# A change to a kernel

A Trainium2 kernel in raw Bass. Each change is traced through the code before it is run; then its result is given, and at the end why.

## The inputs

From the reference program:

~~~python
D_MODEL = 1024
BATCH = 1
SEQ = 128
DEPTH = 2
DEC_BATCH = 1
DEC_SEQ = 256
PAST_LEN = 128
GRID_W = 64
N_EVEN = (DEPTH + 1) // 2
N_ODD = DEPTH // 2
CONV_DIM = 512
CONV_K = 3
POOL_WINDOWS = (2, 4, 8, 16)
N_POOL = 4
POOL_DIM = 512
POOL_GROUP = POOL_DIM // N_POOL
EVEN_IN = 3 * CONV_DIM + POOL_DIM
EVEN_MIX = CONV_DIM + POOL_DIM
N_HEADS = 8
QK_NOPE = 128
QK_ROPE = 64
QK_HEAD = QK_NOPE + QK_ROPE
V_DIM = 128
Q_RANK = 384
KV_RANK = 256
ROPE_THETA = 10000.0
Q_BLOCK = 128
FNET_GROUPS = 4
FNET_GROUP_DIM = 64
FNET_DIM = FNET_GROUPS * FNET_GROUP_DIM
ODD_IN = Q_RANK + KV_RANK + QK_ROPE + FNET_DIM
ODD_MIX = N_HEADS * V_DIM + FNET_DIM
D_FF = 2816
N_EXPERTS = 8
TOP_K = 2
D_FF_EXPERT = 1792
ALPHA = (2 * DEPTH) ** 0.25
BETA = (8 * DEPTH) ** -0.25
LN_EPS = 1e-5
RMS_EPS = 1e-6
kernel_name = "hybrid_diffusion_prefix_trunk_step"
~~~

The reference program's inputs, by name, type and shape:

~~~text
x_prompt: float32 [1, 128, 1024]
x_sample: float32 [1, 256, 1024]
cache_ckv: float32 [1, 1, 128, 256]
cache_kpe: float32 [1, 1, 128, 64]
c: float32 [1, 1024]
c_ctx: float32 [1024]
ada_w: float32 [2, 1024, 6144]
ada_b: float32 [2, 6144]
ln_g: float32 [2, 2, 1024]
ln_b: float32 [2, 2, 1024]
ev_w_in: float32 [1, 1024, 2048]
ev_conv_w: float32 [1, 3, 512]
ev_pool_w: float32 [1, 4, 128, 128]
ev_pool_scale: float32 [1, 512]
ev_w_out: float32 [1, 1024, 1024]
ffn_w_gate: float32 [1, 1024, 2816]
ffn_w_up: float32 [1, 1024, 2816]
ffn_w_down: float32 [1, 2816, 1024]
od_w_in: float32 [1, 1024, 960]
od_q_norm: float32 [1, 384]
od_kv_norm: float32 [1, 256]
od_w_q_b: float32 [1, 384, 1536]
od_w_kv_b: float32 [1, 256, 2048]
od_fnet_w: float32 [1, 256, 256]
od_w_out: float32 [1, 1280, 1024]
moe_router: float32 [1, 1024, 8]
moe_w_gate: float32 [1, 8, 1024, 1792]
moe_w_up: float32 [1, 8, 1024, 1792]
moe_w_down: float32 [1, 8, 1792, 1024]
~~~

## The kernel

This version passes the check below. Parts that the changes do not touch are left out, as marked.

~~~python
from collections import namedtuple
from contextlib import ExitStack
import numpy as np
import concourse.bass as bass
from concourse import mybir
F32 = mybir.dt.float32
F32R = mybir.dt.float32r
I32 = mybir.dt.int32
ALU = mybir.AluOpType
ACT = mybir.ActivationFunctionType
AX = mybir.AxisListType
P = 128
D = 1024
KD = D // P
SEQ, DEC, PAST = 128, 256, 128
TOK = SEQ + DEC
NG = TOK // P
# ... lines 18 to 36 left out
SLOT = 6144
PANEL = SLOT // KD
NPANEL = 6 * D // PANEL
UCOL = 256
UNITS_FF = FF // UCOL
# ... lines 42 to 52 stand in the diff
        self.blocks = {1: EB, 2: 4, 4: 2}[streams]
        self.first = {1: (0,), 2: (0, EB - 4), 4: (0, 2, 4, EB - 2)}[streams]
        self.width = self.blocks * P
        self.gate, self.up, self.turned, self.tokens, self.down = gate, up, turned, tokens, down
    def home(self, b):
        st = max(i for i, f in enumerate(self.first) if f <= b)
        return (b - self.first[st]) * P + st * self.n
# ... lines 60 to 67 left out
PASSES = (
# ... lines 69 to 75 left out
)
NS = len(PASSES)
# ... lines 78 to 85 stand in the diff
PASS_OF = of_rank(lambda p: p)
ROWS_OF = of_rank(lambda p: P if p == NS else sum(b.n for b in PASSES[p][1:] if b))
def columns(parts):
    at, out = 0, {}
# ... lines 90 to 140 left out
        at = 0
# ... lines 142 to 150 left out
        self.n, self.landed = 0, [0] * RING
    def take(self, dmas):
        n, at = self.n, self.n % RING
# ... lines 154 to 158 left out
        self.landed = [a + b for a, b in zip(self.landed, landed)]
class Ring:
    def __init__(self):
        self.landed, self.used, self.units = [0] * 4, [0] * 4, {}
    def unit(self, name, slot, dmas):
        before = self.used[slot]
# ... lines 165 to 169 left out
        self.eng, self.sem, self.n = eng, sem, 0
# ... lines 171 to 178 left out
    for name, at in ((("evin", 0), 3), (("ada", 3), 0), (("evin", 1), 1), (("ada", 4), 2), (("evin", 2), 3),
                     (("ada", 5), 0), (("evin", 3), 1), (("ada", 6), 2), (("ada", 7), 3)):
# ... lines 181 to 183 left out
    for n, at in ((8, 3), (9, 2)):
        r.unit(("ada", n), at, 1)
    before_ff = list(r.used)
    for name, at in ((("ada", 11), 3), (("odin", 0), 1), (("odin", 1), 2), (("ada", 12), 0), (("ada", 13), 0)):
# ... lines 188 to 190 left out
    for name, at in ((("odout", 0), 2), (("ada", 14), 0), (("odout", 1), 1), (("ada", 15), 3)):
# ... lines 192 to 200 left out
def build(nc, x_prompt, x_sample, cache_ckv, cache_kpe, c, c_ctx, ada_w, ada_b, ln_g, ln_b, ev_w_in, ev_conv_w,
# ... lines 202 to 205 left out
    with ctx:
        def sb(name, shape, dt=F32):
            return ctx.enter_context(nc.sbuf_tensor("sb_" + name, shape, dt))
        def sem(name):
            return ctx.enter_context(nc.semaphore(name))
# ... lines 211 to 213 left out
        WR = sb("ring", [P, 4, SLOT])
        ring_at = nc.sbuf_base - 4 * 4 * SLOT
# ... lines 216 to 220 left out
        ht_at = nc.sbuf_base - 4 * KD * TOK
# ... lines 222 to 230 left out
        COLS = sb("cols", [P, NROWS])
# ... lines 232 to 240 left out
        SCR = sb("scratch", [P, SCRATCH])
        scratch_at = nc.sbuf_base - 4 * SCRATCH
        PS = ctx.enter_context(nc.psum_tensor("ps", [P, 8, 512], F32))
# ... lines 244 to 246 left out
        ident = cst("ident")
# ... lines 248 to 254 left out
        ZW, UW = SEQ + DEC + 4, SEQ + DEC + 32
        UX, UB, Z, UP, ICNT, SA, SBB, CV, MIX, PW = carve(
            4 * TOK, 4 * TOK, 4 * ZW, 4 * UW, 4 * TOK, UW, UW, ZW, 8 * TOK, 4 * P)
        r4 = lambda a, n: a.rearrange("p (a n) -> p a n", a=n)
        UX, UB, Z, UP, ICNT, MIX, PW = (r4(a, n) for a, n in
# ... lines 260 to 265 left out
        HX = AS[:, :].rearrange("p (s k n) -> p s k n", s=2, k=KD)
        HOME = SCR[:, 2560:2560 + SLOT]
        (U, KDUP, CK, _, _, KPT, OC, FNW, GT, AT) = carve(
            NG * ODD_IN, 4 * P, KVR, 3 * TOK, 2 * 512, 512, ODD_ROWS.shape[1], 2 * FD, 2 * TOK, 4992)
# ... lines 270 to 275 left out
        QN, QP, RT, KT, VV, PB, PTB = (AT[:, int(a):int(b)] for a, b in zip(cut[:-1], cut[1:]))
        QN, KT, VV, PB, PTB = (r4(a, n) for a, n in ((QN, 2), (KT, 2), (VV, 4), (PB, 2), (PTB, 2)))
        pair_at = [ring_at + 4 * SLOT * PAIR_SLOT[b] for b in range(2)]
        PWS = [nc.alloc_sbuf_tensor_at(f"sb_pair_w{b}", [P, 2, PAIR_W], F32R, offset=pair_at[b]) for b in range(2)]
        QHI = nc.alloc_sbuf_tensor_at("sb_query_hi", [P, 3, TOK], F32R, offset=pair_at[0] + 8 * PAIR_W)
        CHI = nc.alloc_sbuf_tensor_at("sb_latent_hi", [P, 2, 512], F32R, offset=pair_at[1] + 8 * PAIR_W)
        qlo_at = NG * ODD_IN + 4 * P + KVR
        QLO = nc.alloc_sbuf_tensor_at("sb_query_lo", [P, 3, TOK], F32R, offset=scratch_at + 4 * qlo_at)
        CLO = nc.alloc_sbuf_tensor_at("sb_latent_lo", [P, 2, 512], F32R, offset=scratch_at + 4 * (qlo_at + 3 * TOK))
        odc = lambda name: OC[:, ODD[name][0]:ODD[name][0] + ODD[name][1]]
# ... lines 286 to 299 stand in the diff
        XEW = nc.alloc_sbuf_tensor_at("sb_whole_x", [P, D], F32, offset=ht_at + 16 * EW)
        EHW = [nc.alloc_sbuf_tensor_at(f"sb_whole_h{u}", [P, EW], F32, offset=turned_at[u][0]) for u in range(2)]
        second_h = {2: (lg_at + 2048, lg_at + 4096), 4: (lg_at + 2048, lg_at + 3072)}
        EHS2 = {st: [nc.alloc_sbuf_tensor_at(f"sb_second_h{st}{u}", [P, 1024 // st], F32, offset=second_h[st][u]) for u in range(2)]
                for st in (2, 4)}
        XES2 = nc.alloc_sbuf_tensor_at("sb_second_x", [P, 512], F32, offset=stg_at)
        XT2 = nc.alloc_sbuf_tensor_at("sb_second_rows", [P, D], F32, offset=lg_at + 4096)
        EH2 = nc.alloc_sbuf_tensor_at("sb_second_hidden", [P, 512], F32, offset=scratch_at + 4 * (9 * EW + D))
        PIDX = nc.alloc_sbuf_tensor_at("sb_static_rows", [P, 2, 16], I32, offset=scratch_at + 4 * 12960)
        YO2 = nc.alloc_sbuf_tensor_at("sb_second_out", [P, 512], F32, offset=scratch_at + 4 * 12992)
        assert 12992 + 512 <= SCRATCH
        HK = SCR[:, 8 * EW + D:8 * EW + D + NG * D].rearrange("p (g n) -> p g n", g=NG)
        PM = T[:, 0:TOK].rearrange("p (g n) -> p g n", g=NG)
        PM2 = T[:, TOK:2 * TOK].rearrange("p (g n) -> p g n", g=NG)
        YG = WR[:, 0, 0:NG * D].rearrange("p (g n) -> p g n", g=NG)
        OH = XT[:, 0:TOK]
        YV = SCR[:, 8 * EW + D:8 * EW + 3 * D].rearrange("p (v n) -> p v n", v=2)
        TW = MS[:, 700:700 + 3 * NE * NG].rearrange("p (e g c) -> p e g c", e=NE, g=NG)
        ROWW = MS[:, 780:786].rearrange("p (a c) -> p a c", a=3)
        ROWF, ROWG = MS[:, 500:516], MS[:, 516:532]
        landed = [sem(f"landed{s}") for s in range(4)]
        used = [sem(f"used{s}") for s in range(4)]
        names = """sc_pad cst_in rows_in x_in half_in home_in stored lnp_in pw_in icnt_in oddc_in cache_in kvn_in
            fnw_in rout_in out_done kv_out rows_t cols_ready sc_ready mm_a mm_b st_a st_b cols_t cols_done mt_ready
            xt_t ht_a ht_d u_ps u_act u_dve z_pad mix_conv pp_ready pm_ps mix_pool y_ps y_half var_ready sd_ready ln_x
            g_ps up_ps sil ff_h odi_ps odu ssq odn kd_ready odt_ps odt_a rot_ps kpt_ready latent_lo pair_hi pair_lo f1_ps fa f2_ps ft
            f3_ps gt pj_ps pj_a pj_d qrot_ps qp_ready s_ps nmax e_done p_ready pt_ps pt_ready o_ps o_ready
# ... lines 327 to 333 stand in the diff
         xt_t, ht_a, ht_d, u_ps, u_act, u_dve, z_pad, mix_conv, pp_ready, pm_ps, mix_pool, y_ps, y_half, var_ready, sd_ready,
         ln_x, g_ps, up_ps, sil, ff_h, odi_ps, odu, ssq, odn, kd_ready, odt_ps, odt_a, rot_ps, kpt_ready, latent_lo, pair_hi, pair_lo,
         f1_ps, fa, f2_ps, ft, f3_ps, gt, pj_ps, pj_a, pj_d, qrot_ps, qp_ready, s_ps, nmax, e_done, p_ready, pt_ps,
# ... lines 337 to 347 stand in the diff
        ff_n, ff_landed = pieces.n, list(pieces.landed)
        FF_UNIT_LANDED = [32 if (r - ff_n) % RING < 4 else 16 for r in range(RING)]
        pieces.skip(RING * (UNITS_FF - 1), [(UNITS_FF - 1) * v for v in FF_UNIT_LANDED])
        FF_LAST = pieces.take(1)
# ... lines 352 to 358 stand in the diff
                r = (first + c) % ESLOTS
                total[r] += 32 if kind == "g" else 16
# ... lines 361 to 366 stand in the diff
                return a * p + b
            j, k = p
            return j * a + (a * (NS + k) + b)
        def owner(p, c):
# ... lines 371 to 413 stand in the diff
            return sum(q < p for q in SECOND) if isinstance(p, int) else len(SECOND)
# ... lines 415 to 421 stand in the diff
            if second or p in WHOLE:
                eng.wait_ge(xe_hi, seen(p, 1 + second))
            else:
                eng.wait_ge(xe_done, split_seen(p, 1) + 1)
        def hidden_split(eng, p, u, second):
            if second or p in WHOLE:
                eng.wait_ge(eht_hi, units_seen(p, u, 1 + second))
            else:
                eng.wait_ge(eht_lo, split_seen(p, 2) + (u + 1))
# ... lines 431 to 433 left out
        def spread(p):
            return SPREAD[blocks_of(p)[0].streams]
        def turn_at(p, before):
            return KD + EB if before in WHOLE else KD + spread(before) + 4
        def streams(bank, b, cols, width):
# ... lines 439 to 460 left out
        def wait_unit(eng, name):
            sl, land, _ = ring.units[name]
# ... lines 463 to 476 left out
        def _(sp):
            def free(name):
                sl, _, before = ring.units[name]
# ... lines 480 to 488 left out
            def raw_free(n, more=0):
                if isinstance(n, int) and n < RING:
                    return
                sp.wait_ge(lo_done, n - (RING - 1) + more)
            def gate_up_piece(piece, gate, up, more=0):
                n, at, _ = piece
                raw_free(n, more)
                dst = RAW[:, at, :].rearrange("p (k n) -> p k n", k=2)
                sp.dma_start(dst[:, :, 0:UCOL], gate).then_inc(raw_in[at], 16)
                sp.dma_start(dst[:, :, UCOL:2 * UCOL], up).then_inc(raw_in[at], 16)
            def down_piece(piece, down, free=False):
                n, at, _ = piece
                if not free:
                    raw_free(n)
                sp.dma_start(RAW[:, at, :], down).then_inc(raw_in[at], 16)
# ... lines 504 to 506 left out
            def ff_gate_up(piece, u, c):
                cols = bass.ds(u * UCOL, UCOL)
                gate_up_piece(piece, fg[:, 2 * c:2 * c + 2, cols], fu[:, 2 * c:2 * c + 2, cols], more=int(c == 0))
# ... lines 510 to 521 stand in the diff
                one, rows, cols = bass.ds(e, 1), slice(k * P, (k + 1) * P), slice(u * EW, (u + 1) * EW)
                sp.dma_start(ERAW[:, r, 0:EW], moe_w_gate[0, one, rows, cols].rearrange("e p n -> p (e n)"))\
                    .then_inc(expert_in[r], 16)
                sp.dma_start(ERAW[:, r, EW:2 * EW], moe_w_up[0, one, rows, cols].rearrange("e p n -> p (e n)"))\
                    .then_inc(expert_in[r], 16)
            def expert_down(piece, e, f):
                r = piece.r
                expert_free(piece)
                sp.dma_start(ERAW[:, r, 0:D], moe_w_down[0, bass.ds(e, 1), f * P:(f + 1) * P, :].rearrange("e p n -> p (e n)"))\
                    .then_inc(expert_in[r], 16)
# ... lines 532 to 580 left out
            def pair(i):
                free(("pair", i))
                at, two = PAIR_SLOT[i % 2], slice(2 * i, 2 * i + 2)
                for k in range(3):
                    sp.dma_start(WR[:, at, 256 * k:256 * (k + 1)].rearrange("p (h c) -> p h c", h=2),
                                 qb[:, k, two, 0:NOPE]).then_inc(landed[at], 16)
                    sp.dma_start(WR[:, at, 768 + P * k:768 + P * (k + 1)].rearrange("p (h c) -> p h c", h=2),
                                 qb[:, k, two, NOPE:NOPE + ROPE]).then_inc(landed[at], 16)
                for k in range(2):
                    sp.dma_start(WR[:, at, 1152 + 256 * k:1408 + 256 * k].rearrange("p (h c) -> p h c", h=2),
                                 kvb[:, k, two, 0:NOPE]).then_inc(landed[at], 16)
                    sp.dma_start(WR[:, at, 1664 + 256 * k:1920 + 256 * k].rearrange("p (h c) -> p h c", h=2),
                                 kvb[:, k, two, NOPE:NOPE + VD]).then_inc(landed[at], 16)
# ... lines 594 to 601 left out
            ada(15)
            sp.wait_ge(used[0], ring.used[0])
# ... lines 604 to 611 stand in the diff
            for c in range(ESLOTS, 2 * KD):
                expert_gate_up(e_piece(0, c), 0, c // KD, c % KD)
# ... lines 614 to 630 left out
            more = more_items(sp)
# ... lines 632 to 650 left out
        def _(pool):
# ... lines 652 to 680 left out
            for g, win in enumerate(WINDOWS):
                pool.wait_ge(u_act, g + 1)
                src, width, step, bufs = UP[:, g, :], UW, 1, (SA, SBB)
# ... lines 684 to 784 left out
        def _(act):
# ... lines 786 to 832 left out
            for half in range(2):
                act.wait_ge(xt_t, 2 * NG)
                act.wait_ge(cols_done, MIXER_PANELS if half else HALF_PANELS)
                for b in range(4):
                    k = half * 4 + b
                    turned = PS[:, 3 * half + 1:3 * half + NG, b * P:(b + 1) * P]
# ... lines 839 to 855 left out
            def high(piece, used_up):
                n, at, land = piece
# ... lines 858 to 944 left out
            for i in range(NH // 2):
# ... lines 946 to 950 left out
                for cc in range(NC6 + 2):
# ... lines 952 to 959 left out
                    if cc >= 2:
# ... lines 961 to 963 left out
                        nc.scalar.copy(PTB[:, b % 2, 0:n], PS[:, 2 + b % 2, 0:n]).then_inc(pt_ready, 1)
# ... lines 965 to 969 left out
            for q in range(2 * NG):
                g, half = divmod(q, 2)
                act.wait_ge(hkt_ps, q + 1)
                nc.scalar.copy(HK[:, g, half * 512:(half + 1) * 512], PS[:, 1 + q, :]).then_inc(hk, 1)
            act.wait_ge(d_ready, 1)
            nc.scalar.activation(MS[:, 3:6], MS[:, 0:3], ACT.Exp).then_inc(ex_ready, 1)
            def expert_high(piece, kind):
                n, r = piece.n, piece.r
# ... lines 978 to 987 stand in the diff
                b, more_rows = blocks_of(p)
                act.wait_ge(disp_ps, seen(p, 1))
# ... lines 990 to 993 left out
                nc.scalar.copy(dst, two(6 if p == 0 else b.tokens[0])[:, 0:w]).then_inc(xe_hi, 1)
                if more_rows:
                    i, b = SECOND.index(p), more_rows
                    bank, col = b.tokens
                    act.wait_ge(disp_ps, seen(p, 2))
# ... lines 999 to 1030 stand in the diff
                    act.wait_ge(pick_sb, seen(p, 1))
                    scale = ROWG[:, p:p + 1]
                else:
                    act.wait_ge(pick_sb, nth(p, 1, len(SECOND) + 3))
                    scale = ROWW[:, 2, 1:2]
                nc.scalar.activation(YO[:, 0:w], two(b.down[0])[:, 0:w], ACT.Identity, scale=scale).then_inc(ysb, 1)
# ... lines 1037 to 1043 stand in the diff
            def expert_highs(p, lo, hi):
                for c in range(lo, hi):
                    expert_high(e_piece(p, c), FIRST_KINDS[c] if p == 0 else ITEM_KINDS[c])
            def pass_highs(p, before):
                turn = turn_at(p, before)
# ... lines 1049 to 1056 left out
                turn = min(ITEM_N, 2 * KD + EB + spread(p) + 4)
# ... lines 1058 to 1078 left out
            more = more_items(act)
# ... lines 1080 to 1087 left out
        def _(dve):
# ... lines 1089 to 1461 left out
            def expert_low(piece, kind):
                r = piece.r
                if piece.whole:
# ... lines 1465 to 1471 stand in the diff
                    expert_low(e_piece(p, c), FIRST_KINDS[c] if p == 0 else ITEM_KINDS[c])
            def row_of(ps, need, row, weight):
# ... lines 1474 to 1478 left out
            def picked(p):
                b, more_rows = blocks_of(p)
                ps, ps2 = pick_banks(p)
                if isinstance(p, int) and p < NS - 1:
                    row_of(ps, seen(p, 1), ROWF[:, p:p + 1], ROWG[:, p:p + 1])
                    target(b, ROWF[:, p:p + 1], PIDX[:, 1, p:p + 1])
                    V.tensor_copy(PIDX[:, 0, p:p + 1], ROWF[:, p:p + 1]).then_inc(pick_sb, 1)
                else:
                    dve.wait_ge(pick_ps, seen(p, 1))
# ... lines 1488 to 1583 left out
            def x_low(p):
                if p in WHOLE:
                    return
                b = blocks_of(p)[0]
                w = KD * b.n
# ... lines 1589 to 1608 stand in the diff
                b = blocks_of(p)[0]
                dve.wait_ge(eht_hi, units_seen(p, u, 1))
                bank = 6 if (p, u) == (0, 0) else b.turned[0]
                V.tensor_tensor(EHS[u][1][:, 0:b.width], two(bank)[:, 0:b.width], EHS[u][0][:, 0:b.width].bitcast(F32),
                                ALU.subtract).then_inc(eht_lo, 1)
            def pass_lows(p, before):
                after = p + 1 if isinstance(p, int) else (p[0], p[1] + 1)
                turn = turn_at(p, before)
                expert_lows(p, 0, 4)
# ... lines 1618 to 1630 stand in the diff
                x_low(after)
                expert_lows(p, turn, ITEM_N)
# ... lines 1633 to 1657 left out
            more = more_items(dve)
            per = 6
            base = ch.n
# ... lines 1661 to 1712 left out
        def _(pe):
            mm, tr = nc.tensor.matmul, nc.tensor.transpose
# ... lines 1715 to 1993 left out
            for j in range(2):
                cols = slice(f0 + j * P, f0 + (j + 1) * P)
# ... lines 1996 to 2016 left out
            for i in range(NH // 2):
                hi, lo = PWS[i % 2][:, 1, :], PWS[i % 2][:, 0, :]
# ... lines 2019 to 2021 left out
                for q in (2, 0, 1):
                    for k in range(3):
                        w = weights(256 * k + P * q if q < 2 else 768 + P * k, P)
                        _, last = product(PS[:, q, 0:TOK], w, (QHI[:, k, :], QLO[:, k, :]), k == 0, k == 2)
# ... lines 2026 to 2028 left out
                for h in range(2):
                    for k in range(2):
                        _, last = product(PS[:, 3 + h, :], weights(1152 + 256 * k + P * h, P), latents(k, slice(0, 512)), k == 0, k == 1)
                    last.then_inc(pj_ps, 1)
                for kg in range(4):
                    for k in range(2):
                        _, last = product(PS[:, 5 + kg // 2, (kg % 2) * 256:(kg % 2 + 1) * 256],
# ... lines 2036 to 2041 left out
                for cc in range(NC6 + 3):
                    if cc < NC6:
# ... lines 2044 to 2047 left out
                        first = mm(PS[:, cc % 2, 0:k1 - k0], QN[:, h, qt * P:(qt + 1) * P], KT[:, h, k0:k1],
# ... lines 2049 to 2128 left out
            def turn_tokens(p):
                b, more_rows = blocks_of(p)
                pe.wait_ge(x_got, nth(p, 16, 16 * (second_before(p) + (more_rows is not None))))
# ... lines 2132 to 2136 left out
                if more_rows:
                    i, b = SECOND.index(p), more_rows
                    bank, col = b.tokens
# ... lines 2140 to 2142 left out
            def three_products(out, left, right, start, stop):
                (lh, ll), (rh, rl) = left, right
                first = mm(out, lh, rh, start=start, stop=False)
                mm(out, lh, rl, start=False, stop=False)
                return first, mm(out, ll, rh, start=False, stop=stop)
# ... lines 2148 to 2162 stand in the diff
                        f, last = each_stream(streams(bank, b, col, b.width), x[:, cols], rights, k == 0 and col == 0,
                                              k == KD - 1 and (b.gate[0] != b.up[0] or (bank, col) == b.up))
                        first = first or f
                return first, last
            def piece_ready(piece):
                if piece.whole:
                    pe.wait_ge(expert_in[piece.r], piece.land)
                else:
# ... lines 2171 to 2219 stand in the diff
                return each_stream(streams(bank, b, 0, w), h[:, cols], [ERAW[:, r, i * w:(i + 1) * w] for i in range(b.streams)],
                                   start, stop)
# ... lines 2222 to 2261 stand in the diff
                    last = tr(PS[:, bank + j // 4, (j % 4) * P:(j % 4 + 1) * P], EH[:, j * P:(j + 1) * P], ident)
# ... lines 2263 to 2275 stand in the diff
                    turn_hidden(p, 1, False)
                    turn_tokens(after)
# ... lines 2278 to 2306 left out
            more = more_items(pe)
# ... lines 2308 to 2337 left out
~~~

## The check

Each version is built for the chip and then run in the instruction-level simulator with its race detector on. The run must end, and the outputs must be finite and agree with the reference within bounds. A version can fail by a data race, a semaphore race, a deadlock, NaN or inf, wrong values, a read of memory that it has not written, or a refusal by the build. The simulator fills memory that was never written with NaN and refuses most reads of bytes that still belong to an earlier tile. The race detector takes semaphore waits and drains, with what follows from them, as order. Queue order serves between TensorE's matmuls and transposes, except in the row-tile case below; on another engine it does not order a compute instruction's write after an earlier compute instruction's read, whatever the distance. It also counts as data races, when nothing orders them, two engines on one PSUM bank and 32-partition quadrant, reads included; two matmuls from different row tiles of one tiling mode into one bank and quadrant; and two Pool instructions in which different Q7 cores both read or both write the same 16 partitions, the cores being counted from each operand's start partition. A wait on an engine's compute instruction covers its earlier compute instructions. Most reads of SBUF or PSUM bytes last written under another tensor's name are refused, padding included.

## Change 1, to the kernel above

~~~diff
--- before.py
+++ after.py
@@ -42,11 +42,11 @@
 EW = FFE // 2
 EHALF = EW // 2
 EB = EW // P
-ESLOTS = 6
+ESLOTS, HSLOTS = 10, 6
 SCRATCH = 13504
 TABLE = 24
 CANDS = 3 * NE
-Piece = namedtuple("Piece", "n r land whole split prior_split")
+Piece = namedtuple("Piece", "n r h land whole split mixed")
 class Rows:
     def __init__(self, streams, start, gate, up, turned, tokens, down):
         self.streams, self.start, self.n = streams, start, P // streams
@@ -78,8 +78,7 @@
 LOOP_RANK = 4
 SECOND = [p for p, (_, _, sec) in enumerate(PASSES) if sec]
 WHOLE = [p for p, (_, b, _) in enumerate(PASSES) if b.streams > 1]
-KEPT = SECOND + WHOLE
-assert not {NS - 1, 0} & set(KEPT)
+assert not {NS - 1, 0} & set(SECOND + WHOLE) and all(p + 1 not in SECOND for p in SECOND)
 SPREAD = {1: 3, 2: 5}
 def of_rank(pick):
     return [pick(next((p for p, x in enumerate(PASSES) if x[0] == r), NS)) for r in range(NE)]
@@ -286,14 +285,15 @@
         dft = lambda name: DC[:, DFT[name][0]:DFT[name][0] + DFT[name][1]]
         ERAW = nc.alloc_sbuf_tensor_at("sb_expert_raw", [P, ESLOTS, 2 * EW], F32, offset=ring_at)
         at = ring_at + 4 * ESLOTS * 2 * EW
-        at += 4 * 2 * EW
-        assert at + 3 * 4 * 4 * EW + 4 * EW <= ring_at + 16 * SLOT
-        split_at = [ht_at] + [at + r * 16 * EW for r in range(3)] + [scratch_at + r * 16 * EW for r in range(2)]
-        EWS = [nc.alloc_sbuf_tensor_at(f"sb_expert_w{r}", [P, 2, 2 * EW], F32R, offset=split_at[r]) for r in range(ESLOTS)]
+        turned_at = ((at, at + 4 * EW), (scratch_at + 4 * (10 * EW + 2 * D), at + 8 * EW))
+        at += 12 * EW
+        high_at = [ht_at, ht_at + 8 * EW, scratch_at, scratch_at + 8 * EW, at, at + 8 * EW]
+        assert at + 16 * EW <= ring_at + 16 * SLOT
+        EHI = [nc.alloc_sbuf_tensor_at(f"sb_expert_hi{h}", [P, 2 * EW], F32R, offset=high_at[h]) for h in range(HSLOTS)]
+        ELO = [nc.alloc_sbuf_tensor_at(f"sb_expert_lo{r}", [P, 2 * EW], F32R, offset=ring_at + r * 8 * EW) for r in range(ESLOTS)]
         XES = nc.alloc_sbuf_tensor_at("sb_expert_x", [P, 2, D], F32R, offset=ht_at + 16 * EW)
         assert 4 * EW + 2 * D <= KD * TOK + 3 * D
         (_, XT, EH, _, YO, _, POSA, MS) = carve(2 * 4 * EW, D, EW, EW, D, D, NE * NG, 900)
-        turned_at = ((at - 8 * EW, at - 4 * EW), (scratch_at + 4 * (10 * EW + 2 * D), at + 3 * 16 * EW))
         EHS = [[nc.alloc_sbuf_tensor_at(f"sb_expert_h{u}{part}", [P, EW], F32R, offset=turned_at[u][part]) for part in range(2)]
                for u in range(2)]
         lg_at = gb_at + 8 * D
@@ -327,7 +327,7 @@
             lg_ps first_hot hkt_ps hk d_ready ex_ready m_ready pos_ps tab_ready pos_ready
             gu_ps esil eh t_ps yd ysb sums_room gates_back one_hot_ready y_gated comb_ps mp_ready disp_ps xe_done h_stored y_stored pick_ps pick_sb x_got rows_zero gate_passed y_full mean_ready sq_ready
             gates_t gates_out x_full hi_done lo_done w_used hx_hi hx_lo fh_hi fh_lo xe_hi eht_hi eht_lo
-            e_hi e_lo e_used dve_chain act_chain pool_chain""".split()
+            e_hi e_lo e_used second_used dve_chain act_chain pool_chain""".split()
         s = {n: sem(n) for n in names}
         (sc_pad, cst_in, rows_in, x_in, half_in, home_in, stored, lnp_in, pw_in, icnt_in, oddc_in, cache_in, kvn_in,
          fnw_in, rout_in, out_done, kv_out, rows_t, cols_ready, sc_ready, mm_a, mm_b, st_a, st_b, cols_t, cols_done, mt_ready,
@@ -337,11 +337,12 @@
          pt_ready, o_ps, o_ready, lg_ps, first_hot, hkt_ps, hk, d_ready, ex_ready, m_ready, pos_ps, tab_ready, pos_ready,
          gu_ps, esil, eh, t_ps, yd, ysb, sums_room, gates_back, one_hot_ready, y_gated, comb_ps, mp_ready, disp_ps, xe_done, h_stored, y_stored, pick_ps, pick_sb, x_got,
          rows_zero, gate_passed, y_full, mean_ready, sq_ready, gates_t, gates_out, x_full, hi_done, lo_done, w_used, hx_hi, hx_lo, fh_hi, fh_lo, xe_hi, eht_hi, eht_lo,
-         e_hi, e_lo, e_used, dve_chain, act_chain, pool_chain) = (s[n] for n in names)
+         e_hi, e_lo, e_used, second_used, dve_chain, act_chain, pool_chain) = (s[n] for n in names)
         y_got = [sem(f"y_got{g}") for g in range(NG)]
         raw_in = [sem(f"raw_in{r}") for r in range(RING)]
-        expert_in = [sem(f"expert_in{r}") for r in range(ESLOTS)]
         ring, ring_before_ff = plan()
+        expert_in = [sem(f"expert_in{r}") for r in range(ESLOTS - 4)] + landed
+        EXPERT_BASE = [0] * (ESLOTS - 4) + ring.landed
         FF_ITERS = (UNITS_FF - 1) // 2
         pieces = Pieces()
         FF_FIRST = [pieces.take(2) for _ in range(4)] + [pieces.take(1)]
@@ -352,7 +353,7 @@
         FIRST_KINDS = "g" * KD + "g" * KD + "d" * EB
         ITEM_KINDS = "g" * KD + "d" * EB + "g" * KD + "d" * EB
         FIRST_N, ITEM_N = len(FIRST_KINDS), len(ITEM_KINDS)
-        assert ITEM_N % ESLOTS == 0
+        assert ITEM_N % ESLOTS == ITEM_N % HSLOTS == 0
         def landings(kinds, first):
             total, out = [0] * ESLOTS, []
             for c, kind in enumerate(kinds):
@@ -361,6 +362,8 @@
                 out.append(total[r])
             return out, total
         FIRST_LANDS, FIRST_TOTAL = landings(FIRST_KINDS, 0)
+        FIRST_LANDS = [v + EXPERT_BASE[c % ESLOTS] for c, v in enumerate(FIRST_LANDS)]
+        FIRST_TOTAL = [v + base for v, base in zip(FIRST_TOTAL, EXPERT_BASE)]
         ITEM_LANDS, ITEM_TOTAL = landings(ITEM_KINDS, FIRST_N)
         def nth(p, a, b=0):
             if isinstance(p, int):
@@ -371,43 +374,29 @@
             if not isinstance(p, int):
                 return p
             return p - 1 if p and KD <= c < KD + EB else p
-        def split_before(p, c):
+        def before_of(passes, p, c):
+            n = 0
+            for q in passes:
+                if not isinstance(p, int) or p > q + 1:
+                    n += ITEM_N
+                elif p == q:
+                    n += sum(owner(q, d) == q for d in range(c))
+                elif p == q + 1:
+                    n += ITEM_N - EB + sum(owner(p, d) == q for d in range(c))
+            return n
+        def e_piece(p, c):
             if p == 0:
-                return c
-            whole = 0
-            for q in WHOLE:
-                if not isinstance(p, int) or p > q + 1:
-                    whole += ITEM_N
-                elif p == q:
-                    whole += sum(owner(q, d) == q for d in range(c))
-                elif p == q + 1:
-                    whole += ITEM_N - EB + sum(owner(p, d) == q for d in range(c))
-            return nth(p, ITEM_N, FIRST_N + c - ITEM_N - whole)
-        def piece_before(p, c):
-            if c >= ESLOTS:
-                return p, c - ESLOTS
-            if isinstance(p, int):
-                return p - 1, c - ESLOTS + (FIRST_N if p == 1 else ITEM_N)
-            return (p[0], p[1] - 1), c - ESLOTS + ITEM_N
-        def e_piece(p, c):
-            prior = None
-            if p != 0 or c >= ESLOTS:
-                q, d = piece_before(p, c)
-                if owner(q, d) not in KEPT:
-                    prior = split_before(q, d)
-            if p == 0:
-                return Piece(c, c % ESLOTS, FIRST_LANDS[c], False, c, prior)
-            r = (FIRST_N + c) % ESLOTS
-            return Piece(nth(p, ITEM_N, FIRST_N + c - ITEM_N), r,
-                         nth(p, ITEM_TOTAL[r], FIRST_TOTAL[r] + ITEM_LANDS[c] - ITEM_TOTAL[r]),
-                         owner(p, c) in WHOLE, split_before(p, c), prior)
+                return Piece(c, c % ESLOTS, c % HSLOTS, FIRST_LANDS[c], False, c, None)
+            r, n = (FIRST_N + c) % ESLOTS, nth(p, ITEM_N, FIRST_N + c - ITEM_N)
+            return Piece(n, r, (FIRST_N + c) % HSLOTS, nth(p, ITEM_TOTAL[r], FIRST_TOTAL[r] + ITEM_LANDS[c] - ITEM_TOTAL[r]),
+                         owner(p, c) in WHOLE, n - before_of(WHOLE, p, c),
+                         before_of(SECOND, p, c) if owner(p, c) in SECOND else None)
         def e_last(more, c):
-            r = (FIRST_N + c) % ESLOTS
+            r, p = (FIRST_N + c) % ESLOTS, (more, 0)
+            n = nth(p, ITEM_N, FIRST_N + c - ITEM_N)
             lands = landings("d" * EB, FIRST_N)[0][c]
-            p = (more, 0)
-            q, d = piece_before(p, c)
-            return Piece(nth(p, ITEM_N, FIRST_N + c - ITEM_N), r, nth(p, ITEM_TOTAL[r], FIRST_TOTAL[r] + lands - ITEM_TOTAL[r]),
-                         False, split_before(p, c), split_before(q, d))
+            return Piece(n, r, (FIRST_N + c) % HSLOTS, nth(p, ITEM_TOTAL[r], FIRST_TOTAL[r] + lands - ITEM_TOTAL[r]),
+                         False, n - before_of(WHOLE, p, c), None)
         def blocks_of(p):
             return PASSES[p][1:] if isinstance(p, int) and p < NS else (full(), None)
         def second_before(p):
@@ -415,7 +404,8 @@
         def seen(p, second=0):
             return nth(p, 1, second_before(p) + second)
         def units_seen(p, u, second=0):
-            return nth(p, 2, 2 * second_before(p) + u * (2 if blocks_of(p)[1] else 1) + second)
+            both = blocks_of(p)[1]
+            return nth(p, 2, 2 * second_before(p) + u * (2 if both else 1) + (3 - second if both and second else second))
         def split_seen(p, a):
             return nth(p, a, -a * sum(q < p if isinstance(p, int) else True for q in WHOLE))
         def tokens_split(eng, p, second):
@@ -510,12 +500,8 @@
             def ff_down(piece, u, b):
                 down_piece(piece, fd[:, bass.ds(u, 1), b, :])
             def expert_free(piece):
-                if isinstance(piece.n, int) and piece.n < ESLOTS:
-                    return
-                if piece.prior_split is None:
+                if not (isinstance(piece.n, int) and piece.n < ESLOTS):
                     sp.wait_ge(e_used, piece.n - (ESLOTS - 1))
-                else:
-                    sp.wait_ge(e_lo, piece.prior_split + 1)
             def expert_gate_up(piece, e, u, k):
                 r = piece.r
                 expert_free(piece)
@@ -604,8 +590,11 @@
             for c in range(3):
                 expert_gate_up(e_piece(0, c), 0, 0, c)
             sp.wait_ge(used[1], ring.used[1])
-            for c in range(3, ESLOTS):
+            for c in range(3, 6):
                 expert_gate_up(e_piece(0, c), 0, 0, c)
+            sp.wait_ge(used[2], ring.used[2])
+            for c in range(6, ESLOTS):
+                expert_gate_up(e_piece(0, c), 0, c // KD, c % KD)
             for g in range(NG):
                 sp.wait_ge(hk, 2 * (g + 1))
                 sp.dma_start(token_rows[g * P:(g + 1) * P, :], HK[:, g, :]).then_inc(h_stored, 16)
@@ -978,10 +967,10 @@
                 if piece.whole:
                     return
                 act.wait_ge(expert_in[r], piece.land)
-                if not (isinstance(n, int) and n < ESLOTS):
-                    act.wait_ge(e_used, n - (ESLOTS - 1))
+                if not (isinstance(n, int) and n < HSLOTS):
+                    act.wait_ge(e_used, n - (HSLOTS - 1))
                 w = 2 * EW if kind == "g" else D
-                nc.scalar.copy(EWS[r][:, 0, 0:w], ERAW[:, r, 0:w]).then_inc(e_hi, 1)
+                nc.scalar.copy(EHI[piece.h][:, 0:w], ERAW[:, r, 0:w]).then_inc(e_hi, 1)
             def two(bank):
                 return PS[:, bank:bank + 2, :].rearrange("p a n -> p (a n)")
             def x_high(p):
@@ -999,32 +988,31 @@
                     nc.scalar.copy(XES2[:, 0:KD * b.n], PS[:, bank, col:col + KD * b.n]).then_inc(xe_hi, 1)
             def gate_silu(p, u):
                 b, more_rows = blocks_of(p)
+                if more_rows:
+                    bank, col = more_rows.gate
+                    act.wait_ge(gu_ps, units_seen(p, u, 2))
+                    nc.scalar.activation(EH2[:, 0:more_rows.width], PS[:, bank, col:col + more_rows.width], ACT.Silu).then_inc(esil, 1)
                 act.wait_ge(gu_ps, units_seen(p, u, 1))
                 if b.streams == 1:
                     dst, src = EH.rearrange("p (a n) -> p a n", a=2), PS[:, 0:2, 0:EHALF]
                 else:
                     dst, src = EH[:, 0:b.width], PS[:, b.gate[0], 0:b.width]
                 nc.scalar.activation(dst, src, ACT.Silu).then_inc(esil, 1)
-                if more_rows:
-                    i, b = SECOND.index(p), more_rows
-                    bank, col = b.gate
-                    act.wait_ge(gu_ps, units_seen(p, u, 2))
-                    nc.scalar.activation(EH2[:, 0:b.width], PS[:, bank, col:col + b.width], ACT.Silu).then_inc(esil, 1)
             def h_high(p, u):
                 b, more_rows = blocks_of(p)
+                if more_rows:
+                    bank, col = more_rows.turned
+                    act.wait_ge(t_ps, units_seen(p, u, 2))
+                    nc.scalar.copy(EHS2[more_rows.streams][u][:, 0:more_rows.width], PS[:, bank, col:col + more_rows.width])\
+                        .then_inc(eht_hi, 1)
                 act.wait_ge(t_ps, units_seen(p, u, 1))
                 bank = 6 if (p, u) == (0, 0) else b.turned[0]
                 dst = EHW[u][:, 0:b.width] if p in WHOLE else EHS[u][0][:, 0:b.width]
                 nc.scalar.copy(dst, two(bank)[:, 0:b.width]).then_inc(eht_hi, 1)
-                if more_rows:
-                    i, b = SECOND.index(p), more_rows
-                    bank, col = b.turned
-                    act.wait_ge(t_ps, units_seen(p, u, 2))
-                    nc.scalar.copy(EHS2[b.streams][u][:, 0:b.width], PS[:, bank, col:col + b.width]).then_inc(eht_hi, 1)
             def y_out(p):
                 b, more_rows = blocks_of(p)
                 w = D // b.streams
-                act.wait_ge(yd, seen(p, 1))
+                act.wait_ge(yd, seen(p, 2 if more_rows else 1))
                 if p != 0:
                     act.wait_ge(y_stored, nth(p, 16, 16 * second_before(p)))
                 if isinstance(p, int) and p < NS - 1:
@@ -1037,7 +1025,7 @@
                 if more_rows:
                     i, b = SECOND.index(p), more_rows
                     w = D // b.streams
-                    act.wait_ge(yd, seen(p, 2))
+                    act.wait_ge(yd, seen(p, 1))
                     act.wait_ge(pick_sb, seen(p, 2))
                     nc.scalar.activation(YO2[:, 0:w], PS[:, b.down[0], 0:w], ACT.Identity, scale=ROWG[:, NS + i:NS + i + 1])\
                         .then_inc(ysb, 1)
@@ -1465,7 +1453,9 @@
                     return
                 w = 2 * EW if kind == "g" else D
                 dve.wait_ge(e_hi, piece.split + 1)
-                V.tensor_tensor(EWS[r][:, 1, 0:w], ERAW[:, r, 0:w], EWS[r][:, 0, 0:w].bitcast(F32), ALU.subtract)\
+                if piece.mixed is not None:
+                    dve.wait_ge(second_used, piece.mixed + 1)
+                V.tensor_tensor(ELO[r][:, 0:w], ERAW[:, r, 0:w], EHI[piece.h][:, 0:w].bitcast(F32), ALU.subtract)\
                     .then_inc(e_lo, 1)
             def expert_lows(p, lo, hi):
                 for c in range(lo, hi):
@@ -1589,20 +1579,19 @@
                 dve.wait_ge(xe_hi, seen(p, 1))
                 V.tensor_tensor(XES[:, 1, 0:w], two(6 if p == 0 else b.tokens[0])[:, 0:w], XES[:, 0, 0:w].bitcast(F32),
                                 ALU.subtract).then_inc(xe_done, 1)
+            def second_hidden(p, u):
+                b = blocks_of(p)[1]
+                bank, col = b.up
+                dve.wait_ge(esil, units_seen(p, u, 2))
+                V.tensor_tensor(EH2[:, 0:b.width], EH2[:, 0:b.width], PS[:, bank, col:col + b.width], ALU.mult).then_inc(eh, 1)
             def hidden(p, u):
-                b, more_rows = blocks_of(p)
+                b = blocks_of(p)[0]
                 dve.wait_ge(esil, units_seen(p, u, 1))
                 if b.streams == 1:
                     V.tensor_tensor(EH.rearrange("p (a n) -> p a n", a=2), EH.rearrange("p (a n) -> p a n", a=2),
                                     PS[:, 2:4, 0:EHALF], ALU.mult).then_inc(eh, 1)
                 else:
                     V.tensor_tensor(EH[:, 0:b.width], EH[:, 0:b.width], PS[:, b.up[0], 0:b.width], ALU.mult).then_inc(eh, 1)
-                if more_rows:
-                    i, b = SECOND.index(p), more_rows
-                    bank, col = b.up
-                    dve.wait_ge(esil, units_seen(p, u, 2))
-                    V.tensor_tensor(EH2[:, 0:b.width], EH2[:, 0:b.width], PS[:, bank, col:col + b.width], ALU.mult)\
-                        .then_inc(eh, 1)
             def h_low(p, u):
                 if p in WHOLE:
                     return
@@ -1618,13 +1607,23 @@
                 if p == 1:
                     left_over()
                 select(after)
-                expert_lows(p, 4, KD + 4)
+                expert_lows(p, 4, KD)
+                if p in SECOND:
+                    second_hidden(p, 0)
+                expert_lows(p, KD, KD + 4)
                 hidden(p, 0)
                 expert_lows(p, KD + 4, turn)
                 h_low(p, 0)
                 picked(after)
-                expert_lows(p, turn, 2 * KD + EB + 4)
-                hidden(p, 1)
+                expert_lows(p, turn, 2 * KD + EB)
+                if p in SECOND:
+                    second_hidden(p, 1)
+                    expert_lows(p, 2 * KD + EB, 2 * KD + EB + 2)
+                    hidden(p, 1)
+                    expert_lows(p, 2 * KD + EB + 2, 2 * KD + EB + 4)
+                else:
+                    expert_lows(p, 2 * KD + EB, 2 * KD + EB + 4)
+                    hidden(p, 1)
                 turn = min(ITEM_N, 2 * KD + EB + spread(p) + 4)
                 expert_lows(p, 2 * KD + EB + 4, turn)
                 h_low(p, 1)
@@ -2148,15 +2147,15 @@
             def each_stream(outs, left, rights, start, stop):
                 made = [mm(out, left, right, start=start, stop=stop) for out, right in zip(outs, rights)]
                 return made[0], made[-1]
-            def gate_up_block(b, x, r, k):
-                first = None
+            def gate_up_block(b, x, piece, k):
+                first, r, hi = None, piece.r, piece.h
                 cols = slice(k * b.n, (k + 1) * b.n)
                 for bank, col, lo in (*b.gate, 0), (*b.up, EW):
                     if b.streams == 1:
                         for h in range(2):
                             half_cols = slice(lo + h * EHALF, lo + (h + 1) * EHALF)
                             f, last = three_products(PS[:, bank + h, 0:EHALF], (x[:, 0, cols], x[:, 1, cols]),
-                                                     (EWS[r][:, 0, half_cols], EWS[r][:, 1, half_cols]), k == 0, k == KD - 1)
+                                                     (EHI[hi][:, half_cols], ELO[r][:, half_cols]), k == 0, k == KD - 1)
                             first = first or f
                     else:
                         rights = [ERAW[:, r, lo + f * P:lo + f * P + b.width] for f in b.first]
@@ -2171,49 +2170,55 @@
                     pe.wait_ge(e_lo, piece.split + 1)
             def gate_up(p, c0, u, owed):
                 b, more_rows = blocks_of(p)
-                if u == 0:
-                    tokens_split(pe, p, 0)
-                    if p != 0:
-                        before = p - 1 if isinstance(p, int) else (p[0], p[1] - 1)
-                        hidden_split(pe, before, 1, 0)
-                        if before in SECOND:
-                            hidden_split(pe, before, 1, 1)
-                elif p == 0:
-                    pe.wait_ge(eh, 1)
-                else:
-                    hidden_split(pe, p, 0, 0)
-                    pe.wait_ge(pick_sb, seen(p + 1, 1 + (p + 1 in SECOND)) if isinstance(p, int) else seen((p[0], p[1] + 1), 1))
                 x = XEW if p in WHOLE else XES
                 def primary(k):
+                    if k == 0 and u == 0:
+                        tokens_split(pe, p, 0)
+                        if p != 0:
+                            before = p - 1 if isinstance(p, int) else (p[0], p[1] - 1)
+                            hidden_split(pe, before, 1, 0)
+                            if before in SECOND:
+                                hidden_split(pe, before, 1, 1)
+                    elif k == 0 and p == 0:
+                        pe.wait_ge(eh, 1)
+                    elif k == 0:
+                        hidden_split(pe, p, 0, 0)
+                        pe.wait_ge(pick_sb, seen(p + 1, 1 + (p + 1 in SECOND)) if isinstance(p, int) else seen((p[0], p[1] + 1), 1))
                     piece = e_piece(p, c0 + k)
                     piece_ready(piece)
-                    first, last = gate_up_block(b, x, piece.r, k)
-                    if owed and k == 0:
+                    first, last = gate_up_block(b, x, piece, k)
+                    if owed and k == 0 and not more_rows:
                         first.then_inc(e_used, 1)
-                    if k == KD - 1:
-                        last.then_inc(gu_ps, 1)
-                    elif not more_rows:
-                        last.then_inc(e_used, 1)
+                    if more_rows and k == KD // 2:
+                        first.then_inc(gu_ps, 1)
+                    last.then_inc(gu_ps if k == KD - 1 else e_used, 1)
                 def secondary(k):
                     if k == 0 and u == 0:
                         tokens_split(pe, p, 1)
                     elif k == 0:
                         hidden_split(pe, p, 0, 1)
-                    _, last = gate_up_block(more_rows, XES2, e_piece(p, c0 + k).r, k)
-                    last.then_inc(gu_ps if k == KD - 1 else e_used, 1)
+                    piece = e_piece(p, c0 + k)
+                    pe.wait_ge(expert_in[piece.r], piece.land)
+                    first, last = gate_up_block(more_rows, XES2, piece, k)
+                    if owed and k == 0:
+                        first.then_inc(e_used, 1)
+                    last.then_inc(second_used, 1)
+                ahead = 4 if more_rows else 0
+                for k in range(ahead):
+                    secondary(k)
                 for k in range(0, KD, 2):
                     primary(k)
                     primary(k + 1)
-                    if more_rows:
-                        secondary(k)
-                        secondary(k + 1)
-            def down_block(b, h, col, r, start, stop):
-                bank, cols = b.down[0], slice(col, col + b.n)
+                    if more_rows and k + ahead < KD:
+                        secondary(k + ahead)
+                        secondary(k + ahead + 1)
+            def down_block(b, h, col, piece, start, stop):
+                bank, cols, r, hi = b.down[0], slice(col, col + b.n), piece.r, piece.h
                 if b.streams == 1:
                     for q in range(2):
                         out_cols = slice(q * 512, (q + 1) * 512)
                         f, last = three_products(PS[:, bank + q, :], (h[0][:, cols], h[1][:, cols]),
-                                                 (EWS[r][:, 0, out_cols], EWS[r][:, 1, out_cols]), start, stop)
+                                                 (EHI[hi][:, out_cols], ELO[r][:, out_cols]), start, stop)
                         first = f if q == 0 else first
                     return first, last
                 w = D // b.streams
@@ -2222,40 +2227,48 @@
             def down(p, u, pieces, between, owed=True):
                 b, more_rows = blocks_of(p)
                 first_of, last_of = (u == 0), (u == 1)
-                hidden_split(pe, p, u, 0)
                 if u == 0 and p != 0:
                     pe.wait_ge(ysb, seen(p))
                 h = EHW[u] if p in WHOLE else EHS[u]
                 def primary(j):
                     piece_ready(pieces[j])
-                    first, last = down_block(b, h, b.home(j), pieces[j].r, first_of and j == 0, last_of and j == EB - 1)
-                    if owed and j == 0:
+                    first, last = down_block(b, h, b.home(j), pieces[j], first_of and j == 0, last_of and j == EB - 1)
+                    if owed and j == 0 and not more_rows:
                         first.then_inc(e_used, 1)
-                    if last_of and j == EB - 1:
-                        last.then_inc(yd, 1)
-                    elif not more_rows:
-                        last.then_inc(e_used, 1)
+                    if more_rows and last_of and j == spread(p):
+                        first.then_inc(yd, 1)
+                    last.then_inc(yd if last_of and j == EB - 1 else e_used, 1)
                 def secondary(j):
                     if j == 0:
                         hidden_split(pe, p, u, 1)
-                    _, last = down_block(more_rows, EHS2[more_rows.streams][u], more_rows.home(j), pieces[j].r,
-                                         first_of and j == 0, last_of and j == EB - 1)
-                    last.then_inc(yd if last_of and j == EB - 1 else e_used, 1)
+                        if u == 0:
+                            pe.wait_ge(eh, units_seen(p, 1, 2))
+                    pe.wait_ge(expert_in[pieces[j].r], pieces[j].land)
+                    first, last = down_block(more_rows, EHS2[more_rows.streams][u], more_rows.home(j), pieces[j],
+                                             first_of and j == 0, last_of and j == EB - 1)
+                    if owed and j == 0:
+                        first.then_inc(e_used, 1)
+                    last.then_inc(second_used, 1)
+                if more_rows:
+                    for j in range(4):
+                        secondary(j)
+                hidden_split(pe, p, u, 0)
                 for j in range(spread(p)):
                     primary(j)
                 between()
                 if more_rows:
-                    for j in range(spread(p)):
+                    for j in range(4, EB):
                         secondary(j)
-                for j in range(spread(p), EB, 2):
-                    pair = range(j, min(j + 2, EB))
-                    for i in pair:
-                        primary(i)
-                    if more_rows:
-                        for i in pair:
-                            secondary(i)
+                for j in range(spread(p), EB):
+                    primary(j)
             def turn_hidden(p, u, owed):
                 b, more_rows = blocks_of(p)
+                if more_rows:
+                    bank, col = more_rows.turned
+                    pe.wait_ge(eh, units_seen(p, u, 2))
+                    for j in range(more_rows.blocks):
+                        last = tr(PS[:, bank, col + j * P:col + (j + 1) * P], EH2[:, j * P:(j + 1) * P], ident)
+                    last.then_inc(t_ps, 1)
                 pe.wait_ge(eh, units_seen(p, u, 1))
                 bank = 6 if (p, u) == (0, 0) else b.turned[0]
                 for j in range(b.blocks):
@@ -2263,13 +2276,6 @@
                     if owed and j == 0:
                         last.then_inc(e_used, 1)
                 last.then_inc(t_ps, 1)
-                if more_rows:
-                    i, b = SECOND.index(p), more_rows
-                    bank, col = b.turned
-                    pe.wait_ge(eh, units_seen(p, u, 2))
-                    for j in range(b.blocks):
-                        last = tr(PS[:, bank, col + j * P:col + (j + 1) * P], EH2[:, j * P:(j + 1) * P], ident)
-                    last.then_inc(t_ps, 1)
             def pass_products(p, before):
                 after = p + 1 if isinstance(p, int) else (p[0], p[1] + 1)
                 def turns():
~~~

### Trace

1. Hunks in order.
 - Constants: `ESLOTS` 6→10, new `HSLOTS` 6; `Piece` gains `h` and `mixed`.
 - Assert: no two adjacent passes in `SECOND`.
 - Layout: `EHI` (6 buffers), `ELO` over `ERAW`, `turned_at` moved.
 - Semaphores: `second_used` added; `expert_in` is 6 semaphores of its own plus `landed[0..3]`, with `EXPERT_BASE`.
 - Counts: `before_of`, `e_piece`, `e_last`; `units_seen` puts the second block first.
 - SP: `expert_free` always waits on `e_used`; pieces 6..9 load after `used[2]`.
 - ACT: `EHI` writes; second block first in `gate_silu` and `h_high`; `yd` targets swapped.
 - DVE: in-place low part, `second_used` wait, `second_hidden`.
 - PE: secondaries run four ahead; increments of `gu_ps`, `yd`, `e_used`, `second_used` rearranged.

2. Layout. EW=896, so a piece is 7168 bytes. `ERAW` is 71680 bytes. Hidden buffers take 10752, to 82432; two highs take 14336, to 96768, and the ring has 98304. `EHI[0..1]` fill ht_at to +14336, exactly where `XES` starts. `EHI[2..3]` use 14336 bytes of a 28672-byte carve. The space closes.

3. `ELO[r]` covers `ERAW[r]` exactly. Does anyone read raw data under the old name after the low write? ACT's raw read is before it by `dve.wait_ge(e_hi, piece.split + 1)`. PE's secondary raw read is before it by `dve.wait_ge(second_used, piece.mixed + 1)`. The next DMA rewrites the piece's full width under `ERAW`, after `e_used`. Whole passes make no `ELO` write. The in-place operation has two SBUF inputs starting on partition 0, a legal form.

4. Counts. FIRST_N=23 and ITEM_N=30, and 30 divides by both 10 and 6. Pass 1, c=0: n=23, r=3, h=5. Pass 2, c=0: n=53, r=3, h=5. For a second pass q, its own window holds 8+8+7=23 owned pieces and the next window 7, so the `mixed` count is 23 plus those already met. Emission order matches it. For the loop's tuple passes, `before_of` gives 30 for each earlier special pass. This closes.

5. Slot release. SP waits `e_used >= n-9`; n=10 needs one release. ACT keeps `e_used >= n-5`. With a full primary, each secondary precedes its primary: sec 0..3, prim 0,1, sec 4,5, prim 2,3, sec 6,7, prim 4..7. In `down` with spread 3: sec 0..3, prim 0..2, sec 4..6, prim 3..6. A whole primary (spread 5) would release piece 4 before sec 4. Its membership in `SECOND` would be seen only in `PASSES`, which is left out; two blocks make sense where the first is full.

6. Signals. The first product of primary 4 increments `gu_ps`, after sec 7, so second +1 and primary +2 match `3 - second`. ACT, DVE and PE all emit second first for `esil`, `eh`, `t_ps`, `eht_hi`. In `down`, the first product of primary 3 increments `yd` after sec 6; primary waits +2 and second +1. The Trainium skill's tensor-engine page says matmuls complete in program order, so the covering holds.

7. Deadlock? Lows 0..3 need secs 0..3, which need only DMA data and split tokens. Low 4 needs sec 4, behind primaries 0,1, whose lows are done. `second_hidden(p, 1)` comes before low 23, and down's sec 0 waits `eh` at exactly that count. The owed release of piece 22 sits on that sec; ACT's high of piece 28 needs it. ACT's order around `gate_silu` is left out, but highs through piece 27 need only releases through 21. No cycle appears.

8. PSUM. Could early secondaries in `down` share a bank with `turn_hidden(p, 1)`? The old code ran secondary down products right after `between()` with no wait on ACT's read of second.turned, so those banks were already distinct. Primary and second gate banks were distinct as well, since ACT read the primary while secs 6,7 wrote. One item stays open: secs 0..3 at u=1 now run before `pe.wait_ge(pick_sb, ...)`. `pick_banks` is left out, so no finding rests on it.

9. Shared semaphores. Piece 6 increments `landed[0]`, 7 `landed[1]`, 8 `landed[2]`, 9 `landed[3]`, by 32 each. Their new waits ask for ring total plus 32. Are the old waits on these semaphores over before the new increments? SP passes `used[0]`, `used[1]` and `used[2]` at their final totals, which closes the first three through `sp.wait_ge(used[s], ring.used[s])`.

10. `landed[3]`: the last ring unit there is `("ada", 15), 3`, issued by `ada(15)` just before `sp.wait_ge(used[0], ...)`. No `used[3]` wait stands between it and piece 9, whose memory lies in ring slot 2 (64512..71680). Piece 9 adds 32 to `landed[3]` while the consumer of ada 15 may still be at its wait for `ring.landed[3]`. The first `hk` wait comes only after piece 9. Only an earlier use of ada 15 than one of the three waited units would order it. `plan` lists odout 0, ada 14, odout 1, ada 15, placing it last. The DMA page of the Trainium skill warns that with two DMAs in flight on one semaphore, the later one's increments can fill the earlier one's count. That is this shape: ada 15's wait could be met by piece 9. The PE lines that would fix the order are left out, so this is likely but not proved.

11. Does the high part in ring slot 3 suffer similarly? ACT writes `EHI[4]` and `EHI[5]` after `hkt_ps`, and a wait on a later PE instruction covers PE's earlier reads. This closes.

12. Weighing. Layout, counts and handshakes hold. The foremost exposure is reuse of `landed[3]` without a wait on `used[3]`: a semaphore race if ada 15 is consumed last, as the list order suggests. Behind it stands the moved pick wait, a possible bank conflict. The forecast is a semaphore race with real doubt; if the version passes, the riskiest new access, the in-place low write, is closed by the `second_used` wait.

Verdict before the run: it fails with a semaphore race (chance of passing: 49 in 100).

### Result

The version failed with a semaphore race.

~~~text
SemaphoreRace: SP (I-348) increments semaphore 103:landed3 from 416 to 432 and is not ordered after PE (I-8201)'s wait for it >= 416, which can be met by SP (I-326) (incremented it to 416) and also by this update: on hardware the wait may pass after either.
~~~

## Trying a fix

Step 10 found this. SP (I-326) brings `landed3` to 416; SP (I-348), a load of piece 9, makes it 432, unordered after PE (I-8201)'s wait for 416. `expert_in` now reuses `landed`, and only `used[0]` to `used[2]` are awaited. SP needs the final `used[3]` count before piece 9.

~~~diff
--- before.py
+++ after.py
@@ -594,4 +594,5 @@
                 expert_gate_up(e_piece(0, c), 0, 0, c)
             sp.wait_ge(used[2], ring.used[2])
+            sp.wait_ge(used[3], ring.used[3])
             for c in range(6, ESLOTS):
                 expert_gate_up(e_piece(0, c), 0, c // KD, c % KD)
~~~

The final `used[3]` count is released by work that follows PE's wait on `landed[3]`, so both increments of piece 9 become ordered after it, as the other three waits do for pieces 6 to 8. The unit is already issued, so a deadlock is unlikely. The main risk is a fault hidden until now: secondary products that run before the `pick_sb` or hidden waits may meet another engine on a PSUM bank, since `PASSES` and `pick_banks` are left out. Chance of passing: 70 in 100.

The patched version failed with a data race.

~~~text
RaceCondition: Single-core race (core 0)
WRITE(sb_ring) without proper synchronization with prior op READ(sb_expert_lo0_65) which is PE instruction #5208, but this WRITE is only synchronized with PE instructions through #5206. The current op is SDMA packets on HWDGE queue of SP (qSPDynamicHW) engines 0,1,2,3,4,5,6,7,8,9,10,11,12,13,14,15 (#552 on engine 0).
Prior Instruction I-11520 :  PE Matmult out=[dt.float32@ps_set+2048:[[4096, 128], [1, 512]]] in=[dt.float32r@sb_expert_lo0_65_set:[[1792, 128], [1, 512]], dt.float32r@sb_expert_h00_76_set+512:[[896, 128], [1, 128]]] start_tensor_calc=False stop_tensor_calc=False tile_size=(128, 128) tile_position=(0, 0) 
[cut]
~~~

### A second try, on top of the first

The `landed3` race is gone; one it hid shows. The DMA on SP's queue writes `sb_ring`, as `YG` does, not `sb_expert_raw`. Its prior read, PE #5208, takes `ELO[0]` against `EHS[0][0]` at column 512: a full `down` at u=0, j=4, piece c=27, as (23+27)%10 is 0. #5206 ends j=3, c=26, which is what the last `e_last` load awaits: c=6 less ten. The final loads fill r=3 to 9, so r=0 to 2 keep c=27 to 29. Before the in-place `ELO`, PE read no full weights there; the unprinted tail likely relied on that. SP has to see c=29 released. The last printed load, in queue before the tail's write, can wait for that, three releases more.

~~~diff
--- before.py
+++ after.py
@@ -47,5 +47,5 @@
 TABLE = 24
 CANDS = 3 * NE
-Piece = namedtuple("Piece", "n r h land whole split mixed")
+Piece = namedtuple("Piece", "n r h land whole split mixed extra", defaults=(0,))
 class Rows:
     def __init__(self, streams, start, gate, up, turned, tokens, down):
@@ -397,5 +397,5 @@
             lands = landings("d" * EB, FIRST_N)[0][c]
             return Piece(n, r, (FIRST_N + c) % HSLOTS, nth(p, ITEM_TOTAL[r], FIRST_TOTAL[r] + lands - ITEM_TOTAL[r]),
-                         False, n - before_of(WHOLE, p, c), None)
+                         False, n - before_of(WHOLE, p, c), None, ESLOTS - EB if c == EB - 1 else 0)
         def blocks_of(p):
             return PASSES[p][1:] if isinstance(p, int) and p < NS else (full(), None)
@@ -502,5 +502,5 @@
             def expert_free(piece):
                 if not (isinstance(piece.n, int) and piece.n < ESLOTS):
-                    sp.wait_ge(e_used, piece.n - (ESLOTS - 1))
+                    sp.wait_ge(e_used, piece.n - (ESLOTS - 1) + piece.extra)
             def expert_gate_up(piece, e, u, k):
                 r = piece.r
~~~

For c=6 the wait becomes n-6, the releases of every piece before the final seven, so the reads of r=0 to 2 precede any later SP write. Piece c=29 is released by `down` at u=0, which needs none of the final loads, so no cycle is seen. The risk lies in the unprinted tail: the write may be issued before that load or reach past r=2, and another fault may be hidden behind it. Chance of passing: 66 in 100.

The patched version passed the check.

The pass confirms both waits together under the check, not on a chip. The `used[3]` wait cures the semaphore race and `extra` the data race. Waiting for c=29 is one release more than `YG` needs: its 12288 bytes span only r=0 and r=1. The last load gives up its overlap with c=27 to c=29. A wait at the write itself, in left-out lines, would spare it. That I-348 loads piece 9 and that the writer is `YG` were guesses. The calls that issue the `e_last` loads are left out too, so the place of the c=6 load, which the try calls printed, before the write in SP's order is not read from code; the pass fits it.

## Why change 1 failed

The first rule: a semaphore wait is a race when it can also be met by an increment that it did not count and that is ordered neither after the wait nor after the counted ones. The message itself gives it. Piece 9's bytes, 64512 to 71680, lie in ring slot 2, so no memory dependency supplies a wait on slot 3. Before change 1 each expert slot had a semaphore of its own.

The second rule: a DMA may overwrite bytes only after every engine's last read of them, and SP is ordered only through the waits that it has passed, with what follows from them. Before change 1 PE read the low part of full weights from `EWS`, outside the raw slots, so in a full pass without a second block only ACT and DVE read the raw slots; for whole passes and second blocks PE already read `ERAW`. `ELO` in place made PE a reader of ring slot 0 in such a full pass too. The slot count decides which pieces are hit: with six slots the seven final loads refilled every slot, and with ten they leave r=0 to r=2, which still hold c=27 to c=29.

A chip can be harmed by the first. The Trainium skill's DMA page says completion is not FIFO and two DMAs in flight on one semaphore can fill each other's count, so PE could read weights that have not landed (not run).

The trace in hindsight. The forecast was right, by the real cause of the first fault. Step 10 decided it. It rested on left-out PE lines for the order in which ada 15 is consumed; the message settles that the wait and the later update are unordered. The trace missed the second fault: step 3 followed `ELO` only up to the next `ERAW` load and did not ask who else writes the ring. So step 12's "Layout, counts and handshakes hold" is false. Step 8's moved `pick_sb` wait and step 5's `SECOND` membership rested on left-out lines. The patched version keeps both, and its run reported nothing there.

To carry over. When a change reuses a DMA completion semaphore for a new stream, check that for every earlier wait on it, either the wait or the increments that it counted are ordered before the first new increment, semaphore by semaphore. Waits that free the memory may cover different slots from the semaphores reused. When a buffer moves in place, check its new reader against every later writer of those bytes, under whatever name.
